# A change to a kernel

A Trainium2 kernel in raw Bass. Each change is traced through the code before it is run; then its result is given, and at the end why.

## The inputs

From the reference program:

~~~python
D_MODEL = 1024
BATCH = 1
SEQ = 512
DEPTH = 2
DEC_BATCH = 8
DEC_SEQ = 1
PAST_LEN = 4096
PAGE_SIZE = 128
D_MIX = D_MODEL
POOL_WIDTH = D_MIX // 4
POOL_WINDOWS = (2, 4, 8, 16)
POOL_GROUPS = len(POOL_WINDOWS)
POOL_GROUP_DIM = POOL_WIDTH // POOL_GROUPS
POOL_STATE = max(POOL_WINDOWS) - 1
MLSTM_WIDTH = D_MIX // 2
MLSTM_HEADS = 4
MLSTM_HEAD_DIM = MLSTM_WIDTH // MLSTM_HEADS
MLSTM_CHUNK = 128
GMLP_WIDTH = D_MIX // 4
GMLP_GROUPS = 4
GMLP_GROUP_DIM = GMLP_WIDTH // GMLP_GROUPS
GMLP_CHUNK = 128
D_IN = POOL_WIDTH + 4 * MLSTM_WIDTH + 2 * MLSTM_HEADS + 2 * GMLP_WIDTH
D_FF = 2816
N_EXPERTS = 8
TOP_K = 2
D_FF_EXPERT = 1408
PLE_DIM = 256
N_DENSE = (DEPTH + 1) // 2
N_MOE = DEPTH // 2
RMS_EPS = 1e-6
kernel_name = "hybrid_pool_mlstm_gmlp_decoder_step"
~~~

The reference program's inputs, by name, type and shape:

~~~text
x_prompt: float32 [1, 512, 1024]
x_sample: float32 [8, 1, 1024]
state_pool: float32 [2, 8, 15, 256]
state_mlstm_C: float32 [2, 8, 4, 128, 128]
state_mlstm_n: float32 [2, 8, 4, 128]
state_mlstm_m: float32 [2, 8, 4]
p_prompt: float32 [2, 1, 512, 256]
p_sample: float32 [2, 8, 1, 256]
norm_mix_pre: float32 [2, 1024]
norm_mix_post: float32 [2, 1024]
norm_ffn_pre: float32 [2, 1024]
norm_ffn_post: float32 [2, 1024]
norm_ple: float32 [2, 1024]
w_in: float32 [2, 1024, 2824]
pool_w: float32 [2, 4, 64, 64]
pool_scale: float32 [2, 256]
mlstm_b_i: float32 [2, 4]
mlstm_b_f: float32 [2, 4]
mlstm_norm_w: float32 [2, 512]
gmlp_norm_w: float32 [2, 256]
gmlp_ws: float32 [2, 4, 128, 128]
gmlp_bs: float32 [2, 4, 128]
w_out: float32 [2, 1024, 1024]
ffn_w_gate: float32 [1, 1024, 2816]
ffn_w_up: float32 [1, 1024, 2816]
ffn_w_down: float32 [1, 2816, 1024]
moe_router_w: float32 [1, 1024, 8]
moe_router_b: float32 [1, 8]
moe_w_gate: float32 [1, 8, 1024, 1408]
moe_w_up: float32 [1, 8, 1024, 1408]
moe_w_down: float32 [1, 8, 1408, 1024]
ple_w_gate: float32 [2, 1024, 1024]
ple_w_proj: float32 [2, 256, 1024]
~~~

## The kernel

This version passes the check below. Parts that the changes do not touch are left out, as marked.

~~~python
import concourse.bass as bass
from concourse import mybir
from contextlib import ExitStack
f32 = mybir.dt.float32
f32r = mybir.dt.float32r
u32 = mybir.dt.uint32
ACT = mybir.ActivationFunctionType
ALU = mybir.AluOpType
AXX = mybir.AxisListType.X
P = 128
DEPTH, DM, SEQ, NB = 2, 1024, 512, 8
TOK = SEQ + NB
HALF = TOK // 2
DC = DM // P
TT = SEQ // P
H, DH = 4, 128
NE, FS = 8, 1408
FCH = FS // P
KMAX = FCH
EPS = 1e-6
QS = float(DH) ** -0.5
# ... lines 22 to 27 left out
Z_POOL, Z_Q, Z_K, Z_V, Z_GV, Z_GU, Z_O = 0, 2, 3, 4, 14, 16, 18
E_AT = (0, 512, 896, 1152)
# ... lines 30 to 49 left out
def ple_base(L):
    return ffn_base(L) + SLICES[L] * (GU_P + DOWN_P)
# ... lines 52 to 55 left out
R_F, R_IG, R_M, R_EM, R_G, R_A = range(6)
C_ID, C_BLK, C_TRI, C_ONE, C_MEAN, C_MEANH, C_INVW, C_RC, C_VAL = 0, 128, 256, 384, 385, 386, 387, 389, 421
NCONST = C_VAL + 5
def build(nc, A, O):
    ctx = ExitStack()
    with ctx:
        def sb(name, shape, dt=f32):
            return ctx.enter_context(nc.sbuf_tensor(name, shape, dt))
        def sem(name):
            return ctx.enter_context(nc.semaphore(name))
        x = sb("x", [P, DC, TOK])
        with nc.sbuf_tensor("hx_lo_b", [P, 2, DM], f32r) as hx_lo_b, nc.sbuf_tensor("in0r", [P, 5, CAP], f32r) as in0r:
# ... lines 68 to 85 left out
        with nc.sbuf_tensor("h_hi", [P, DC, TOK], f32r) as h_hi, \
                nc.sbuf_tensor("h_lo", [P, DC, TOK], f32r) as h_lo:
            pass
        with nc.sbuf_tensor("y_hi", [P, DC, TOK], f32r) as y_hi, \
                nc.sbuf_tensor("y_lo", [P, DC, TOK], f32r) as y_lo:
            pass
        with nc.sbuf_tensor("htok", [P, 5, DM], f32) as htok:
            pass
        with nc.sbuf_tensor("dw", [P, 5, DM], f32r) as dw:
            pass
        with nc.sbuf_tensor("rows_raw", [P, 5, DM], f32), nc.sbuf_tensor("hx_lo_a", [P, 3, DM], f32r) as hx_lo_a:
            pass
        ra = sb("region_a", [P, 2 * DC * TOK])
        with nc.sbuf_tensor("gu", [P, FCH, TOK], f32) as gu, nc.sbuf_tensor("ring_more", [P, RING - 8, DM], f32) as ring_more:
            pass
        with nc.sbuf_tensor("rows", [H, 6, TOK], f32) as rows:
            pass
        with nc.sbuf_tensor("gu_hi", [P, FCH, TOK], f32r) as gu_hi, \
                nc.sbuf_tensor("gu_lo", [P, FCH, TOK], f32r) as gu_lo:
            pass
        with nc.sbuf_tensor("rows_back", [P, 4 * DM], f32), nc.sbuf_tensor("put7", [P, TOK], f32r) as put7, \
                nc.sbuf_tensor("put7x", [P, TOK], f32r) as put7x:
            pass
        with nc.sbuf_tensor("hx_hi", [P, 5, DM], f32r) as hx_hi:
            pass
        ry = sb("region_y", [P, 2 * DC * TOK])
        rb = sb("region_b", [P, 2 * (FCH - DC) * TOK])
        EXT = PST + SEQ
        with nc.sbuf_tensor("p_hi", [P, 2, TOK], f32r) as p_hi, \
                nc.sbuf_tensor("p_lo", [P, 2, TOK], f32r) as p_lo:
            pass
        rc = sb("region_c", [P, 2, 2, EXT])
        with nc.sbuf_tensor("wlo", [P, 4, KMAX * P], f32r) as wlo, nc.sbuf_tensor("whi", [P, 4, KMAX * P], f32r) as whi:
# ... lines 119 to 124 left out
        with nc.sbuf_tensor("ys1", [P, DM], f32) as ys1:
            pass
        with nc.sbuf_tensor("yhl", [P, 2, 2, P], f32r) as yhl, nc.sbuf_tensor("yxhl", [P, 2, 2, P], f32r) as yxhl:
# ... lines 128 to 167 left out
        def view(region, at, *shape):
            n = 1
            for s in shape:
                n *= s
            v = region[:, at:at + n]
            if len(shape) == 1:
                return v, at + n
            if len(shape) == 2:
                v = v.rearrange("p (a b) -> p a b", b=shape[1])
            if len(shape) == 3:
                v = v.rearrange("p (a b c) -> p a b c", b=shape[1], c=shape[2])
            return v, at + n
# ... lines 180 to 184 left out
        E, a = view(ry, a, E_AT[3] + P)
# ... lines 186 to 191 left out
        kws, a = view(ry, a, H, NB)
        dcs, a = view(ry, a, H, 3, NB)
        nT, a = view(ry, a, H, NB)
        nn, a = view(ry, a, H, NB)
        qn, a = view(ry, a, H, NB)
        numS, a = view(ry, a, H, NB)
# ... lines 198 to 209 stand in the diff
        in0, a = view(rb, a, 5, CAP)
        assert a <= 2 * (FCH - DC) * TOK
        hn_b, a = view(rb, spare_at, 2, TOK)
# ... lines 213 to 255 left out
        ident = const[:, C_ID:C_ID + P]
# ... lines 257 to 259 left out
        def bcol(c):
            return const[:, c:c + 1].to_broadcast([P, P])
        def pick(k, n, m=P):
            return const[0:k, n:n + 1].to_broadcast([k, m])
        def two(ap):
# ... lines 265 to 272 stand in the diff
        staged = [sem(f"staged{n}") for n in range(4)]
        hi_done, lo_done = sem("hi_done"), sem("lo_done")
        pe_slab = sem("pe_slab")
        pair_free = [sem("pair_free0"), sem("pair_free1")]
# ... lines 277 to 286 left out
        gate_act, gate_pool, gate_scan = (sem(s) for s in ("gate_act", "gate_pool", "gate_scan"))
        lay_in = sem("lay_in")
        m_out = sem("m_out")
# ... lines 290 to 293 left out
        st_k, st_den, st_d, st_num, st_mean, st_in, st_r, st_y = (
# ... lines 295 to 304 stand in the diff
        sig_o, y_hi_ok, y_ok = sem("sig_o"), sem("y_hi_ok"), sem("y_ok")
# ... lines 306 to 347 left out
        def head_of(n, at):
            h, rest = divmod(n - at, 3)
            return h if rest == 0 and 0 <= h < H else None
# ... lines 351 to 353 left out
        def _(sp):
# ... lines 355 to 420 left out
        def _(pool):
# ... lines 422 to 443 left out
            def add_x(N):
                for c in range(1, DC, 2):
                    pool.wait_ge(ut_ready, N * DC + c + 1)
                    pool.tensor_tensor(x[:, c], x[:, c], ut[:, 1], ALU.add).then_inc(x_pool, 1)
            for L in range(DEPTH):
# ... lines 449 to 455 left out
                for g in range(4):
                    o = 64 * (g % 2)
                    pool.dma_start(bdw[o:o + 64, g // 2, o:o + 64], A["pool_w"][L, g]).then_inc(lay_in, 16)
                    pool.dma_start(bsb[o:o + 64, g // 2, :], A["gmlp_bs"][L, g].partition_broadcast(64)).then_inc(lay_in, 16)
                if L:
                    pool.wait_ge(pair_free[1], ple_base(0) + 1)
# ... lines 462 to 464 left out
                for h in range(2):
                    pool.dma_start(Cb[:, h], A["state_C_t"][L, h]).then_inc(C_in[h], 16)
# ... lines 467 to 477 left out
                pool.tensor_tensor(tsm[:, :], rows[:, R_F, SEQ:TOK], m0[:, L, :], ALU.add).then_inc(gate_pool, 1)
                pool.wait_ge(gate_scan, L + 1)
                pool.tensor_tensor(rows[:, R_A, 0:SEQ], rows[:, R_IG, 0:SEQ], rows[:, R_G, 0:SEQ], ALU.subtract)
                pool.tensor_tensor(rows[:, R_A, SEQ:TOK], rows[:, R_IG, SEQ:TOK], rows[:, R_M, SEQ:TOK], ALU.subtract)
                pool.drain()
# ... lines 483 to 493 stand in the diff
                pool.memset(rc[:, :, :, 0:PST], 0.0)
                pool.tensor_copy(rc[:, 0, :, PST:EXT], z[:, Z_POOL:Z_POOL + 2, 0:SEQ])
                pool.drain()
                def window(g):
# ... lines 498 to 513 left out
                    if g == 3:
                        ins.then_inc(pool_win, 1)
# ... lines 516 to 521 stand in the diff
                    pool.wait_ge(cn_ready, H * L + h + 1)
                    pool.dma_start(O["new_C_sample"][L, h], Cb[:, h % 2]).then_inc(C_st, 16)
                for h in range(H):
                    hn = H * L + h
                    for i in range(TT):
                        n = TT * hn + i
                        pool.wait_ge(e_ready, n + 1)
# ... lines 529 to 531 left out
                        if i == 3:
                            masked.then_inc(e_mask, 1)
                        if i == 0:
                            pool.wait_ge(kv_ev, hn + 1)
                        if i == 0 and h:
                            pool.wait_ge(c_ready, hn)
                        if i == 3:
# ... lines 539 to 551 stand in the diff
                    pool.wait_ge(c_ev, hn + 1)
                    pool.dma_start(O["new_C_prompt"][L, 0, h], Cout[:, 0:P]).then_inc(c_out, 16)
                    pool.dma_start(O["new_n_prompt"][L, 0, h].rearrange("(k a) -> k a", a=1), Cout[:, P:P + 1]).then_inc(c_out, 16)
                    if 1 <= h < H - 1:
                        pool.wait_ge(C_st, 16 * hn)
                        pool.wait_ge(cq_done, hn)
                        pool.dma_start(Cb[:, (h + 1) % 2], A["state_C_t"][L, h + 1]).then_inc(C_in[(h + 1) % 2], 16)
# ... lines 559 to 563 left out
                for h in range(H - 1):
# ... lines 565 to 567 left out
                    pool.tensor_tensor(at, z[:, Z_Q + 3 * h, 0:SEQ], at, ALU.mult).then_inc(hy2, 1)
# ... lines 569 to 623 left out
        def _(pe):
            def mm(out, lhsT, rhs, start=True, stop=True):
                return nc.tensor.matmul(out, lhsT, rhs, start=start, stop=stop)
            def mean(N, c):
                pe.wait_ge(sq_ready, sq_at(N) + c + 1)
                if N in IN_FOUR:
                    for j in range(4):
                        last = mm(aux[32 * j:32 * (j + 1), 0, 0:QUART], const[:, C_MEAN:C_MEAN + 1].to_broadcast([P, 32]),
                                  sq[:, c % 4, QUART * j:QUART * (j + 1)], c == 0, c == DC - 1)
                else:
                    for a in range(2):
                        last = mm(aux[:, a, 0:HALF], bcol(C_MEAN), two(sq[:, c % 4])[:, a], c == 0, c == DC - 1)
                last.then_inc(sq_used, 1)
            def spread(N):
                pe.wait_ge(sq_ready, sq_at(N) + DC + 1)
                for j in range(4):
                    last = mm(aux[:, j // 2, QUART * (j % 2):QUART * (j % 2 + 1)], const[:, C_ID + 32 * j:C_ID + 32 * j + 1].to_broadcast([P, P]),
                              rn4[:, :])
                last.then_inc(rn_t, 1)
            def spread_behind(N):
                def ready(k):
                    if k == 2:
                        spread(N)
                return ready
# ... lines 648 to 665 left out
            def slab(q, par, s, kc, rhs_hi, rhs_lo, order=None, ready=None, out=None, frees=False):
                ks = range(kc) if order is None else order
                w = 2 * par + s
                pe.wait_ge(lo_done, q * 2 + (s + 1))
                if out is None:
                    out = lin[:, 2 * s:2 * s + 2]
                    if not (isinstance(q, int) and q == 0):
                        pe.wait_ge(pair_free[s], q)
                for k in ks:
                    whk, wlk = whi[:, w, k * P:(k + 1) * P], wlo[:, w, k * P:(k + 1) * P]
                    st, en = k == ks[0], k == ks[-1]
                    if ready is not None:
                        ready(k)
                    for a in range(2):
                        o = out[:, a, 0:HALF]
                        mm(o, whk, two(rhs_hi[:, k])[:, a], st, False)
                        mm(o, whk, two(rhs_lo[:, k])[:, a], False, False)
                    for a in range(2):
                        last = mm(out[:, a, 0:HALF], wlk, two(rhs_hi[:, k])[:, a], False, en)
                    if frees and not en:
                        last.then_inc(h_free, 1)
                last.then_inc(pe_slab, 1)
            def both(q, ready):
                pe.wait_ge(lo_done, q * 2 + 2)
                for s in range(2):
                    pe.wait_ge(pair_free[s], q)
                for k in range(DC):
                    ready(k)
                    for s in range(2):
                        w = 2 * (q % 2) + s
                        whk, wlk = whi[:, w, k * P:(k + 1) * P], wlo[:, w, k * P:(k + 1) * P]
                        for a in range(2):
                            o = lin[:, 2 * s + a, 0:HALF]
                            mm(o, whk, two(h_hi[:, k])[:, a], k == 0, False)
                            mm(o, whk, two(h_lo[:, k])[:, a], False, False)
                        for a in range(2):
# ... lines 702 to 717 stand in the diff
                        first = isinstance(i, int) and i == 0 and s == 0
                        slab(q, par, s, kc[s], *rhs[s], order, ready if first else None)
                        if first and after_first is not None:
# ... lines 721 to 724 left out
            def project_p(L, n):
                q, s, b = ple_base(L), n // 4, n % 2
                w = 2 * (q % 2) + s
                if n % 4 == 0:
                    pe.wait_ge(lo_done, q * 2 + s + 1)
                if n < 2:
                    pe.wait_ge(pair_free[b], q)
# ... lines 732 to 734 left out
                for k in range(2):
                    at = slice((2 * (n % 4) + k) * P, (2 * (n % 4) + k + 1) * P)
                    for a in range(2):
                        o = lin[:, 2 * b + a, 0:HALF]
                        mm(o, whi[:, w, at], two(p_hi[:, k])[:, a], k == 0, False)
                        mm(o, whi[:, w, at], two(p_lo[:, k])[:, a], False, False)
# ... lines 741 to 751 stand in the diff
                    for i in range(TT):
                        nc.tensor.transpose(aux[:, 2, i * H:(i + 1) * H], rows[:, R_A, i * P:(i + 1) * P], ident[0:H, 0:H])
                    for i in range(TT):
                        nc.tensor.transpose(aux[:, 2, (TT + i) * H:(TT + i + 1) * H], rows[:, R_EM, i * P:(i + 1) * P], ident[0:H, 0:H])
                    mm(aux[:, 2, 2 * TT * H:2 * TT * H + 3 * H * NB], const[0:H, C_ONE:C_ONE + 1].to_broadcast([H, P]),
                       rows[:, R_F, 0:3 * H * NB]).then_inc(acol_t, 1)
                h = head_of(n, 8)
                if h is not None:
                    hn = H * L + h
                    pe.wait_ge(w_ready, TT * (hn + 1))
# ... lines 762 to 766 left out
                if h is not None:
# ... lines 768 to 774 left out
                    for i in range(TT):
                        nc.tensor.transpose(aux[:, 1, i * P:(i + 1) * P], z[:, Z_V + 3 * h, i * P:(i + 1) * P], ident)
# ... lines 777 to 782 stand in the diff
                    pe.wait_ge(kv_ev, hn + 1)
# ... lines 784 to 798 stand in the diff
                    last.then_inc(nd_ready, 1)
                    pe.wait_ge(kw_ready, TT * (hn + 1))
# ... lines 801 to 814 stand in the diff
                        mm(aux[:, 1 + j, :], blk, gr[:, j, 0:SEQ])
# ... lines 816 to 844 left out
            for L in range(DEPTH):
# ... lines 846 to 869 left out
                if L:
# ... lines 871 to 902 left out
                    def first_slots_in():
                        for part in range(2):
                            for k in range(DC):
                                if part == 0 and k == DC - 1:
                                    pe.wait_ge(in0_ok, 2)
                                for t in range(5):
# ... lines 909 to 913 left out
                                    rows = hx_lo(t) if part else hx_hi[:, t]
# ... lines 915 to 1045 left out
                    def experts_by_all():
# ... lines 1047 to 1074 left out
                        for d in range(DC):
                            slab_all(NE - 1, 2 * FCH + d, d % 2, FCH + d // 2, FCH, lambda k: gu[:, k])
                            nc.tensor.transpose(aux[0:NE, 0, 0:NE], ident[0:NE, 0:NE], ident[0:NE, 0:NE]).then_inc(yx_t, 1)
                        for e in range(NE - 1):
                            pe.wait_ge(xs_in, e * 32 + 32)
                            for k in range(DC):
                                nc.tensor.transpose(aux[0:NE, k % 2, 0:NE], ident[0:NE, 0:NE], ident[0:NE, 0:NE]).then_inc(xg_t, 1)
                        nc.tensor.transpose(aux[0:NE, 0, 0:NE], ident[0:NE, 0:NE], ident[0:NE, 0:NE]).then_inc(put_t, 1)
                        for t in range(5):
                            nc.tensor.transpose(aux[0:NE, 0, 0:NE], ident[0:NE, 0:NE], ident[0:NE, 0:NE]).then_inc(cb_t, 1)
# ... lines 1085 to 1112 left out
                else:
                    project_p(1, 2)
                    pe.wait_ge(oh_acc, DC)
                    mean_of_sum(5 * L + 3)
                    for n in range(3, DC):
# ... lines 1118 to 1147 stand in the diff
        @block.scalar
        def _(act):
            def cp(out, in_, **k):
                return nc.scalar.activation(out, in_, ACT.Copy, **k)
            def split(q, par, s, kc):
                slot = 2 * par + s
                act.wait_ge(staged[slot], (q + (2 - par)) * 8)
                cp(whi[:, slot, 0:kc * P], wst[:, slot, 0:kc * P]).then_inc(hi_done, 1)
# ... lines 1156 to 1175 left out
            def root(N):
                act.wait_ge(sq_used, (N + 1) * DC)
                if N in IN_FOUR:
                    nc.scalar.activation(rn4[:, :], aux[:, 0, 0:QUART], ACT.Ln, bias=epsc[:, :])
                    act.drain()
                    nc.scalar.activation(rn4[:, :], rn4[:, :], ACT.Exp, scale=-0.5).then_inc(sq_ready, 1)
                    act.wait_ge(rn_t, IN_FOUR.index(N) + 1)
                    cp(two(rn), aux[:, 0:2, 0:HALF]).then_inc(r_ready, 1)
# ... lines 1184 to 1186 left out
                nc.scalar.activation(rn, rn, ACT.Exp, scale=-0.5).then_inc(r_ready, 1)
# ... lines 1188 to 1230 left out
            def mixers(L, n):
                if n == 0:
# ... lines 1233 to 1242 left out
                    nc.scalar.activation(rows[:, R_EM], rows[:, R_EM], ACT.Ln, bias=one[0:H]).then_inc(gate_act, 1)
                if n == 3:
                    act.wait_ge(gate_pool, 2 * L + 2)
# ... lines 1246 to 1253 left out
                if n == 4:
                    act.wait_ge(acol_t, L + 1)
                    cp(tcol[:, :, :], aux[:, 2, 0:2 * TT * H].rearrange("p (r n) -> p r n", r=2))
                    cp(dcs[:, :, :, :], aux[:, 2, 2 * TT * H:2 * TT * H + 3 * H * NB].rearrange("p (h r b) -> p h r b", r=3, b=NB)).then_inc(acol_ok, 1)
                h = head_of(n, 8)
                if h is not None:
                    act.wait_ge(hm, H * L + h + 1)
                    cp(z[:, Z_Q + 3 * h, 0:SEQ], aux[:, 0, :], scale=cols[:, 84 + 4 * L + h:85 + 4 * L + h]).then_inc(hr, 1)
                h = head_of(n, 5)
                if h is not None:
                    hn = H * L + h
                    act.wait_ge(kv_t, hn + 1)
                    if hn:
                        act.wait_ge(c_ready, hn)
                        act.wait_ge(kw_ready, TT * hn)
                    cp(vtok[:, :, 0:P], aux[:, 1, :].rearrange("p (i d) -> p i d", d=P))
# ... lines 1270 to 1278 stand in the diff
                    hn = H * L + h
                    act.wait_ge(nd_den, hn + 1)
# ... lines 1281 to 1284 left out
                    nc.scalar.activation(rms[:, :], rms[:, :], ACT.Exp, scale=-0.5).then_inc(sq_then_rms, 1)
                    act.wait_ge(c_ready, hn + 1)
                    if hn:
# ... lines 1288 to 1296 stand in the diff
                if n == 17:
                    z_in(act, L, Z_GV + 1)
                    for j in range(2):
# ... lines 1300 to 1307 stand in the diff
                        nc.scalar.activation(gr[:, j, 0:SEQ], aux[:, 1 + j, :], ACT.Ln, bias=epsc[:, :])
# ... lines 1309 to 1311 left out
                    for j in range(2):
                        nc.scalar.activation(gr[:, j], gr[:, j], ACT.Exp, scale=-0.5).then_inc(g_r, 1)
# ... lines 1314 to 1322 left out
                if n == 20:
# ... lines 1324 to 1330 left out
                    nc.scalar.activation(sqS[:, :, :], sqS[:, :, :], ACT.Exp, scale=-0.5).then_inc(st_r, 1)
# ... lines 1332 to 1618 left out
        def _(dve):
            def tt(out, a, b, op):
                return nc.vector.tensor_tensor(out, a, b, op)
            def stt(out, a, s, b, op0, op1):
                return nc.vector.scalar_tensor_tensor(out=out, in0=a, scalar=s, in1=b, op0=op0, op1=op1)
# ... lines 1624 to 1651 left out
            def low_h(N, w, c):
                dve.wait_ge(h_hi_ok, N * DC + c + 1)
                stt(h_lo[:, c], x[:, c], cols[:, w + c:w + c + 1], h_hi[:, c].bitcast(f32), ALU.mult, ALU.subtract).then_inc(h_ready, 1)
            def normed(N, w, h=None, sums=None):
                for c in range(DC + 2):
                    if h is not None and c >= 2:
                        low_h(*h, c - 2)
                    if c < DC:
                        if N or c >= 2:
                            dve.wait_ge((x_dve, x_pool)[c % 2], N * DC // 2 + c // 2)
                        stt(ut[:, c % 2], acc[:, c], cols[:, w + c:w + c + 1], rn, ALU.mult, ALU.mult).then_inc(ut_ready, 1)
                    if c % 2 and c < DC:
                        dve.wait_ge(ut_ready, N * DC + c)
                        tt(x[:, c - 1], x[:, c - 1], ut[:, 0], ALU.add).then_inc(x_dve, 1)
                    if sums is not None:
                        add_squares(sums, c - 2)
            def mixers(L, n):
                if n == 0:
                    dve.wait_ge(gates, L + 1)
                    tt(two(rows[:, R_IG]), aux[0:H, 2:4, 0:HALF], two(rn[0:H]), ALU.mult)
                    tt(two(rows[:, R_F]), aux[32:32 + H, 2:4, 0:HALF], two(rn[32:32 + H]), ALU.mult).then_inc(gates_in, 1)
                if n == 1:
                    dve.wait_ge(gate_pool, 2 * L + 1)
                    nc.vector.tensor_tensor_scan(rows[:, R_G, 0:SEQ], rows[:, R_F, 0:SEQ], rows[:, R_A, 0:SEQ], 0.0, ALU.add, ALU.add)
                    nc.vector.tensor_tensor_scan(rows[:, R_M, 0:SEQ], rows[:, R_F, 0:SEQ], rows[:, R_IG, 0:SEQ], 0.0, ALU.add, ALU.max)
                    tt(rows[:, R_M, SEQ:TOK], tsm[:, :], rows[:, R_IG, SEQ:TOK], ALU.max).then_inc(gate_scan, 1)
# ... lines 1678 to 1692 left out
                h = head_of(n, 6)
                if h is not None:
                    hn = H * L + h
# ... lines 1696 to 1710 stand in the diff
                    dve.wait_ge(nd_ready, hn + 1)
                    nc.vector.tensor_copy(pairs(den), nd[:, :, :, P]).then_inc(nd_den, 1)
                    dve.drain()
                    stt(pairs(dneg), pairs(den), -1.0, em_col[:, :, :, h], ALU.mult, ALU.max)
# ... lines 1715 to 1719 left out
                    nc.vector.tensor_reduce(rms[:, :], z[:, Z_K + 3 * h, 0:SEQ].rearrange("p (t d) -> p t d", d=P), AXX, ALU.add)
                    dve.drain()
                    stt(rms[:, :], rms[:, :], 1.0 / DH, den[:, :], ALU.mult, ALU.add).then_inc(ms_ok, 1)
# ... lines 1723 to 1739 stand in the diff
                    dve.drain()
                    tt(nn[:, :, :], nn[:, :, :], kws[:, :, :], ALU.add)
                    dve.drain()
                    tt(qn[:, :, :], z[:, Z_Q:Z_Q + 3 * H:3, SEQ:TOK], nn[:, :, :], ALU.mult).then_inc(st_k, 1)
# ... lines 1744 to 1750 left out
                if n == 18:
                    for j in range(2):
                        dve.wait_ge(g_r, 2 * L + j + 1)
                        stt(z[:, Z_GV + j], z[:, Z_GV + j], cols[:, 92 + 2 * L + j:93 + 2 * L + j], gr[:, j], ALU.mult, ALU.mult).then_inc(g_vn, 1)
                if n == 20:
                    dve.wait_ge(st_mean, L + 1)
                    stt(sqS[:, :, :], dS[:, :, :], EPS, aux[:, 0, 0:H * NB].rearrange("p (h b) -> p h b", b=NB),
                        ALU.mult, ALU.add).then_inc(st_in, 1)
# ... lines 1759 to 2124 left out
def kernel(**inputs):
# ... lines 2126 to 2136 left out
    for g, w in enumerate(WINDOWS):
        rows, j = slice(64 * (g % 2), 64 * (g % 2) + 64), g // 2
# ... lines 2139 to 2158 left out
    laid = {"shape_constants": const, "columns": columns.T,
            "x_t": tokens(inputs["x_prompt"], inputs["x_sample"]).reshape(DC, P, TOK).swapaxes(0, 1),
            "p_t": tokens(inputs["p_prompt"], inputs["p_sample"]).reshape(DEPTH, 2, P, TOK),
            "w_in_slabs": slabs(w_in[:, :, at]),
# ... lines 2163 to 2169 stand in the diff
            "moe_w_up": slabs(inputs["moe_w_up"]).reshape(NE * FCH, P, DM),
            "moe_w_down_last": slabs(np.asarray(inputs["moe_w_down"])[0, NE - 1])}
    for name in ("w_out", "ffn_w_gate", "ffn_w_up", "ple_w_gate"):
        laid[name] = slabs(inputs[name])
# ... lines 2174 to 2186 left out
    out["y_prompt"], out["y_sample"] = y[None, :SEQ], y[SEQ:, None]
    tail = out["pool_tail"].transpose(0, 3, 2, 1).reshape(DEPTH, PST + NB, 2 * P)
# ... lines 2189 to 2195 stand in the diff
        "y_prompt", "y_sample", "new_pool_prompt", "new_C_prompt", "new_n_prompt", "new_m_prompt",
        "new_pool_sample", "new_C_sample", "new_n_sample", "new_m_sample", "new_gmlp_v_sample"))
~~~

## The check

Each version is built for the chip and then run in the instruction-level simulator with its race detector on. The run must end, and the outputs must be finite and agree with the reference within bounds. A version can fail by a data race, a semaphore race, a deadlock, NaN or inf, wrong values, a read of memory that it has not written, or a refusal by the build. The simulator fills memory that was never written with NaN and refuses most reads of bytes that still belong to an earlier tile.

## Change 1, to the kernel above

~~~diff
--- before.py
+++ after.py
@@ -198,12 +198,14 @@
         sqS, a = view(ry, a, H, NB)
         dS, a = view(ry, a, H, NB)
         gsm, a = view(ry, a, 2, NB)
-        vs, a = view(ry, a, 2, P)
+        vws, a = view(ry, a, H, NB)
+        kq, a = view(ry, a, 2, P)
         assert a <= 2 * DC * TOK
         gr, a = view(ry, heads_at, 2, TOK)
         vnt, a = view(ry, heads_at, 2, TT, P)
         Cb, a = view(rb, 0, 2, NB, P)
         Ct, a = view(rb, a, NB, P)
+        kq_all, _ = view(ry, 0, 2, NB, P)
         assert a <= 2 * (FCH - DC) * TOK
         spare_at = FCH * TOK + (RING - 8) * DM - 2 * DC * TOK
         gs, a = view(rb, spare_at, FCH, CAP)
@@ -265,8 +267,7 @@
             return ap.rearrange("p (a b) -> p a b", b=HALF)
         xslot = nc.dram_tensor("xslot", (NSLOT, DM), f32).ap()
         yslot = nc.dram_tensor("yslot", (NBACK + 1, DM), f32).ap()
-        grows = nc.dram_tensor("grows", (DEPTH, H, SEQ), f32).ap()
-        vrows = nc.dram_tensor("vrows", (DEPTH, H, NB, DH), f32).ap()
+        kqrows = nc.dram_tensor("kqrows", (DEPTH, H, 2, NB, DH), f32).ap()
         lin = ctx.enter_context(nc.psum_tensor("lin", [P, 4, 512], f32))
         aux = ctx.enter_context(nc.psum_tensor("aux", [P, 4, 512], f32))
         nd = aux[:, 2:4, 0:2 * (P + 1)].rearrange("p a (b c) -> p a b c", c=P + 1)
@@ -295,10 +296,10 @@
             sem(s) for s in ("st_k", "st_den", "st_d", "st_num", "st_mean", "st_in", "st_r", "st_y"))
         C_in = [sem("C_in0"), sem("C_in1")]
         C_st = sem("C_st")
-        vs_ev, vs_st, ct_in, cn_ready, cq_done = (
-            sem(s) for s in ("vs_ev", "vs_st", "ct_in", "cn_ready", "cq_done"))
-        kv_t, kv_ev, g_st, g_in, e_ready, e_mask, s_ready, w_ready = (
-            sem(s) for s in ("kv_t", "kv_ev", "g_st", "g_in", "e_ready", "e_mask", "s_ready", "w_ready"))
+        kq_ev, kq_st, k_in, q_in, cn_ready, cq_done = (
+            sem(s) for s in ("kq_ev", "kq_st", "k_in", "q_in", "cn_ready", "cq_done"))
+        kv_t, kv_ev, gb_ready, e_ready, e_mask, s_ready, w_ready = (
+            sem(s) for s in ("kv_t", "kv_ev", "gb_ready", "e_ready", "e_mask", "s_ready", "w_ready"))
         nd_ready, nd_den, sq_then_rms, ms_ok, h_row, kw_ready, c_ready, c_ev, c_out = (
             sem(s) for s in ("nd_ready", "nd_den", "sq_then_rms", "ms_ok", "h_row", "kw_ready", "c_ready", "c_ev", "c_out"))
         hm, hr, hy2 = (sem(s) for s in ("hm", "hr", "hy2"))
@@ -483,11 +484,6 @@
                 pool.tensor_tensor(rows[:, R_G, 0:SEQ], rows[:, R_G, 0:SEQ], rows[:, R_M, 0:SEQ], ALU.subtract)
                 pool.tensor_tensor(rows[:, R_G, SEQ:TOK], tsm[:, :], rows[:, R_M, SEQ:TOK],
                                    ALU.subtract).then_inc(gate_pool, 1)
-                pool.wait_ge(gate_pool, 2 * L + 2)
-                pool.dma_start(grows[L], rows[:, R_G, 0:SEQ]).then_inc(g_st, 16)
-                pool.wait_ge(g_st, 16 * (L + 1))
-                for h in range(H):
-                    pool.dma_start(z[:, Z_O + h, 0:SEQ], grows[L, h].partition_broadcast(P)).then_inc(g_in, 16)
                 z_in(pool, L, 0)
                 z_in(pool, L, 1)
                 pool.dma_start(O["pool_tail"][L], z[:, Z_POOL:Z_POOL + 2, SEQ - PST:TOK]).then_inc(out_st, 16)
@@ -516,6 +512,7 @@
                     pool.drain()
                 window(0)
                 window(1)
+                pool.wait_ge(gate_pool, 2 * L + 2)
                 pool.dma_start(O["new_m_prompt"][L].rearrange("a h -> h a"), rows[:, R_M, SEQ - 1:SEQ]).then_inc(m_out, 16)
                 pool.dma_start(O["new_m_sample"][L].rearrange("b h -> h b"), rows[:, R_M, SEQ:TOK]).then_inc(m_out, 16)
                 def store_state(h):
@@ -539,13 +536,18 @@
                             pool.wait_ge(e_mask, hn + 1)
                         end = E_AT[i] + SEQ - P * i
                         pool.tensor_scalar(kw[:, i], ktok[:, i], E[:, end - 1:end], None, ALU.mult).then_inc(kw_ready, 1)
-                    pool.wait_ge(vs_ev, hn + 1)
-                    pool.dma_start(vrows[L, h], vs[0:NB, h % 2]).then_inc(vs_st, 16)
+                    pool.wait_ge(kq_ev, hn + 1)
+                    pool.dma_start(kqrows[L, h].rearrange("r b k -> b r k"), kq[0:NB]).then_inc(kq_st, 16)
                     if h:
                         store_state(h - 1)
-                    pool.wait_ge(vs_st, 16 * (hn + 1))
-                    pool.dma_start(Ct[:, :, :].rearrange("p b v -> p (b v)"),
-                                   vrows[L, h].rearrange("b v -> (b v)").partition_broadcast(P)).then_inc(ct_in, 16)
+                    pool.wait_ge(kq_st, 16 * (hn + 1))
+                    if h == 0:
+                        pool.wait_ge(m_out, 32 * (L + 1))
+                    if hn:
+                        pool.wait_ge(cq_done, hn)
+                    for r, landed in enumerate((k_in, q_in)):
+                        pool.dma_start(kq_all[:, r].rearrange("p b k -> p (b k)"),
+                                       kqrows[L, h, r].rearrange("b k -> (b k)").partition_broadcast(P)).then_inc(landed, 16)
                     if h < 2:
                         pool.drain()
                         window(2 + h)
@@ -702,16 +704,6 @@
                             last = mm(lin[:, 2 * s + a, 0:HALF], wlk, two(h_hi[:, k])[:, a], False, k == DC - 1)
                         if k == DC - 1:
                             last.then_inc(pe_slab, 1)
-            def chunk_of_slab(q, s, k, out):
-                w = 2 * (q % 2) + s
-                whk, wlk = whi[:, w, k * P:(k + 1) * P], wlo[:, w, k * P:(k + 1) * P]
-                for a in range(2):
-                    mm(out[:, a, 0:HALF], whk, two(h_hi[:, k])[:, a], k == 0, False)
-                    mm(out[:, a, 0:HALF], whk, two(h_lo[:, k])[:, a], False, False)
-                for a in range(2):
-                    last = mm(out[:, a, 0:HALF], wlk, two(h_hi[:, k])[:, a], False, k == DC - 1)
-                if k == DC - 1:
-                    last.then_inc(pe_slab, 1)
             def stream(base, pairs, kc, rhs, ready=None, after_slab=None, order=None, after_first=None, flat=False):
                 def body(q, i, par):
                     for s in range(2):
@@ -741,11 +733,6 @@
                     for a in range(2):
                         last = mm(lin[:, 2 * b + a, 0:HALF], wlo[:, w, at], two(p_hi[:, k])[:, a], False, k == 1)
                 last.then_inc(*((pe_slab, 1) if n % 4 == 3 else (pp_mm, 1)))
-            def read_state(L, h, out):
-                pe.wait_ge(cn_ready, H * L + h + 1)
-                for b in range(NB):
-                    last = mm(out[:, b:b + 1], Cb[:, h % 2, b], z[:, Z_Q + 3 * h, SEQ + b:SEQ + b + 1])
-                last.then_inc(cq_done, 1)
             def mixers(L, n):
                 if n == 4:
                     pe.wait_ge(gate_act, 2 * L + 2)
@@ -777,6 +764,7 @@
                     for i in range(TT):
                         last = nc.tensor.transpose(aux[:, 2, i * P:(i + 1) * P], z[:, Z_K + 3 * h, i * P:(i + 1) * P], ident)
                     last.then_inc(kv_t, 1)
+                    mm(aux[:, 3, :], pick(H, h), rows[:, R_G, 0:SEQ]).then_inc(gb_ready, 1)
                 h = head_of(n, 6)
                 if h is not None:
                     hn = H * L + h
@@ -784,15 +772,17 @@
                     if hn:
                         pe.wait_ge(hr, hn)
                     for i, o in enumerate((aux[:, 1, :], aux[:, 2, 0:384], aux[:, 0, 0:256], aux[:, 0, 256:384])):
+                        if i == 1:
+                            nc.tensor.transpose(aux[0:NB, 2, 384:512], z[:, Z_Q + 3 * h, SEQ:TOK], ident)
                         if i == 2:
-                            nc.tensor.transpose(aux[0:NB, 0, 384:512], z[:, Z_V + 3 * h, SEQ:TOK], ident)
+                            nc.tensor.transpose(aux[0:NB, 0, 384:512], z[:, Z_K + 3 * h, SEQ:TOK], ident)
                         mm(o, z[:, Z_K + 3 * h, i * P:(i + 1) * P], z[:, Z_Q + 3 * h, i * P:SEQ]).then_inc(s_ready, 1)
                 h = head_of(n, 7)
                 if h is not None:
                     hn = H * L + h
                     pe.wait_ge(e_ready, TT * (hn + 1))
                     for t in range(TT):
-                        pe.wait_ge(w_ready, TT * hn + max(t, 1) + 1)
+                        pe.wait_ge(w_ready, TT * hn + max(t, 2) + 1)
                         for i in range(t + 1):
                             at = E_AT[i] + (t - i) * P
                             last = mm(nd[:, t // 2, t % 2], E[:, at:at + P], vtok[:, i, :], i == 0, i == t)
@@ -801,14 +791,11 @@
                     for i in range(TT):
                         last = mm(aux[:, 1, 0:P + 1], kw[:, i], vtok[:, i, :], i == 0, i == TT - 1)
                     last.then_inc(c_ready, 1)
-                    if h:
-                        read_state(L, h - 1, aux[:, 1, 132:140])
                     if h == H - 1:
                         pe.wait_ge(st_k, L + 1)
                         mm(aux[:, 1, 144:144 + H * NB], bcol(C_ONE), qn.rearrange("p h b -> p (h b)")).then_inc(st_den, 1)
                 if n == 18:
                     pe.wait_ge(hr, H * (L + 1))
-                    read_state(L, H - 1, aux[:, 0, 0:NB])
                     pe.wait_ge(g_sq, 2 * L + 2)
                     pe.wait_ge(c_ev, H * (L + 1))
                     for j in range(2):
@@ -1118,30 +1105,12 @@
                         project_p(1, n)
                 chunk = new_h(2 * L + 2, 5 * L + 4)
                 def gate_ready(k):
-                    if 1 <= k <= 4:
+                    chunk(k)
+                    if L == 0 and 1 <= k <= 4:
                         project_p(0, k + 3)
-                    chunk(k)
-                def two_gates():
-                    q = ple_base(L) + 1
-                    pe.wait_ge(lo_done, q * 2 + 2)
-                    for k in range(DC):
-                        chunk(k)
-                        chunk_of_slab(q, 0, k, aux[:, 2:4])
-                        if k == 3:
-                            pe.wait_ge(pair_free[1], q)
-                        if k >= 3:
-                            chunk_of_slab(q, 1, k - 3, lin[:, 2:4])
-                    mean(5 * L + 4, DC - 1)
-                    for k in range(DC - 3, DC):
-                        if k == DC - 1:
-                            spread(5 * L + 4)
-                        chunk_of_slab(q, 1, k, lin[:, 2:4])
-                if L:
-                    two_gates()
-                for n in range(2 if L else 0, DC):
+                for n in range(DC):
                     q = ple_base(L) + 1 + n // 2
-                    slab(q, q % 2, n % 2, DC, h_hi, h_lo, None,
-                         gate_ready if n == 0 else spread_behind(5 * L + 4) if n == 1 else None,
+                    slab(q, q % 2, n % 2, DC, h_hi, h_lo, None, gate_ready if n == 0 else spread_behind(5 * L + 4) if n == 1 else None,
                          aux[:, 2:4] if n == 0 else None, L == 0 and n == DC - 1)
                     if n == 0:
                         mean(5 * L + 4, DC - 1)
@@ -1270,9 +1239,9 @@
                     if h == 0:
                         cp(vtok[:, :, P:P + 1], one.to_broadcast([P, TT]).rearrange("p (i a) -> p i a", a=1))
                     cp(ktok[:, :, :], aux[:, 2, :].rearrange("p (i d) -> p i d", d=P), scale=QS).then_inc(kv_ev, 1)
-                    act.wait_ge(g_in, 16 * H * (L + 1))
+                    act.wait_ge(gb_ready, hn + 1)
                     for i in range(TT):
-                        nc.scalar.activation(E[:, E_AT[i]:E_AT[i] + SEQ - i * P], z[:, Z_O + h, i * P:SEQ], ACT.Exp,
+                        nc.scalar.activation(E[:, E_AT[i]:E_AT[i] + SEQ - i * P], aux[:, 3, i * P:SEQ], ACT.Exp,
                                              bias=acol[:, i, h:h + 1]).then_inc(e_ready, 1)
                 h = head_of(n, 7)
                 if h is not None:
@@ -1288,9 +1257,6 @@
                         act.wait_ge(c_out, 32 * hn)
                     if h == H - 1:
                         act.wait_ge(st_den, L + 1)
-                    if h:
-                        act.wait_ge(cq_done, H * L + h)
-                        cp(numS[:, h - 1, :], aux[:, 1, 132:140])
                     if h == H - 1:
                         cp(dS[:, :, :], aux[:, 1, 144:144 + H * NB].rearrange("p (h b) -> p h b", b=NB)).then_inc(st_d, 1)
                     cp(Cout[:, :], aux[:, 1, 0:P + 1]).then_inc(c_ev, 1)
@@ -1300,8 +1266,6 @@
                         nc.scalar.activation(gr[:, j], z[:, Z_GV + j], ACT.Square).then_inc(g_sq, 1)
                 if n == 18:
                     act.wait_ge(cq_done, H * (L + 1))
-                    cp(numS[:, H - 1, :], aux[:, 0, 0:NB])
-                    act.drain()
                     nc.scalar.activation(sqS[:, :, :], numS[:, :, :], ACT.Square).then_inc(st_num, 1)
                     act.wait_ge(g_mean, L + 1)
                     for j in range(2):
@@ -1696,15 +1660,16 @@
                     for i, o in enumerate((aux[:, 1, :], aux[:, 2, 0:384], aux[:, 0, 0:256], aux[:, 0, 256:384])):
                         if i == 2:
                             dve.wait_ge(s_ready, TT * hn + TT)
-                            if hn >= 2:
-                                dve.wait_ge(vs_st, 16 * (hn - 1))
-                            nc.vector.tensor_copy(vs[0:NB, h % 2], aux[0:NB, 0, 384:512]).then_inc(vs_ev, 1)
+                            if hn:
+                                dve.wait_ge(kq_st, 16 * hn)
+                            nc.vector.tensor_copy(kq[0:NB], aux[0:NB, 0:3:2, 384:512]).then_inc(kq_ev, 1)
                         dve.wait_ge(kw_ready, TT * hn + i + 1)
                         if i < 2:
                             dve.wait_ge(s_ready, TT * hn + i + 1)
                         w = E[:, E_AT[i]:E_AT[i] + SEQ - i * P]
                         stt(w, o, QS, w, ALU.mult, ALU.mult).then_inc(w_ready, 1)
                     stt(kws[:, h, :], z[:, Z_K + 3 * h, SEQ:TOK], QS, dcs[:, h, 2, :], ALU.mult, ALU.mult)
+                    stt(vws[:, h, :], z[:, Z_V + 3 * h, SEQ:TOK], QS, dcs[:, h, 2, :], ALU.mult, ALU.mult)
                 h = head_of(n, 7)
                 if h is not None:
                     hn = H * L + h
@@ -1723,17 +1688,29 @@
                     dve.wait_ge(sq_then_rms, 2 * hn + 2)
                     tt(by_rows(h), nd[:, :, :, 0:P], rms[:, :].rearrange("p (a b c) -> p a b c", b=2, c=1).to_broadcast([P, 2, 2, P]),
                        ALU.mult).then_inc(h_row, 1)
+                def state_out(h):
+                    hn = H * L + h
+                    dve.wait_ge(q_in, 16 * (hn + 1))
+                    dve.drain()
+                    tt(Ct[:, :, :], Cb[:, h % 2], kq_all[:, 1], ALU.mult)
+                    dve.drain()
+                    nc.vector.tensor_reduce(numS[:, h, :], Ct[:, :, :], AXX, ALU.add).then_inc(cq_done, 1)
+                h = head_of(n, 9)
+                if h is not None and h < H - 1:
+                    state_out(h)
                 h = head_of(n, 8)
                 if h is not None:
                     hn = H * L + h
-                    dve.wait_ge(ct_in, 16 * (hn + 1))
+                    dve.wait_ge(k_in, 16 * (hn + 1))
                     dve.wait_ge(C_in[h % 2], 16 * (2 * L + h // 2 + 1))
                     old = Cb[:, h % 2]
                     across = [P, NB, P]
-                    tt(Ct[:, :, :], Ct[:, :, :], kws[:, h, :].rearrange("p (b a) -> p b a", a=1).to_broadcast(across), ALU.mult)
+                    tt(Ct[:, :, :], kq_all[:, 0], vws[:, h, :].rearrange("p (b a) -> p b a", a=1).to_broadcast(across), ALU.mult)
                     tt(old, old, dcs[:, h, 1, :].rearrange("p (b a) -> p b a", a=1).to_broadcast(across), ALU.mult)
                     dve.drain()
                     tt(old, old, Ct[:, :, :], ALU.add).then_inc(cn_ready, 1)
+                    if h == H - 1:
+                        state_out(h)
                 if n == 15:
                     z_in(dve, L, Z_K + 3 * (H - 1))
                     tt(nn[:, :, :], nT[:, :, :], dcs[:, :, 1, :], ALU.mult)
@@ -2163,7 +2140,7 @@
             "state_pool_t": np.moveaxis(np.asarray(inputs["state_pool"]).reshape(DEPTH, NB, PST, 2, P), 4, 1)
             .transpose(0, 1, 4, 2, 3).reshape(DEPTH, P, 2 * NB * PST),
             "state_n_t": np.asarray(inputs["state_mlstm_n"]).transpose(0, 3, 2, 1),
-            "state_C_t": np.asarray(inputs["state_mlstm_C"]).transpose(0, 2, 3, 1, 4),
+            "state_C_t": np.asarray(inputs["state_mlstm_C"]).transpose(0, 2, 4, 1, 3),
             "gmlp_ws_t": np.asarray(inputs["gmlp_ws"]).transpose(0, 3, 1, 2),
             "ffn_w_down": slabs(down.reshape(SLICES[0], FS, DM)),
             "moe_w_gate": slabs(inputs["moe_w_gate"]).reshape(NE * FCH, P, DM),
@@ -2189,7 +2166,7 @@
     out["new_pool_prompt"] = tail[:, None, :PST]
     old = out["new_pool_sample"]
     out["new_pool_sample"] = np.concatenate([old[:, :, :PST - 1], tail[:, PST:, None]], axis=2)
-    out["new_C_sample"] = out["new_C_sample"].transpose(0, 3, 1, 2, 4)
+    out["new_C_sample"] = out["new_C_sample"].transpose(0, 3, 1, 4, 2)
     out["new_n_sample"] = out["new_n_sample"].transpose(0, 3, 2, 1)
     out["new_gmlp_v_sample"] = out["new_gmlp_v_sample"].transpose(0, 3, 2, 1).reshape(DEPTH, NB, 1, 2 * P)
     return tuple(np.ascontiguousarray(out[name]) for name in (
~~~

### Trace

1. The hunks in order.
 - `vs` goes; `vws` [H,NB], `kq` [2,P] and `kq_all` at `ry` offset 0 arrive.
 - DRAM `grows`/`vrows` give way to `kqrows`. Semaphores `vs_*`, `ct_in`, `g_st`, `g_in` give way to `kq_ev`, `kq_st`, `k_in`, `q_in`, `gb_ready`.
 - Pool: the gate broadcast into `z` goes, `gate_pool` is waited before the m stores, k/q rows go out and return broadcast.
 - PE: `chunk_of_slab`, `read_state` and `two_gates` go; a `gb` matmul writes `aux` bank 3; Q and K sample transposes go to banks 2 and 0; the nd wait uses `max(t, 2)`; `gate_ready` swaps its two calls.
 - ACT: exp reads bank 3; the `numS` copies go.
 - DVE: `kq` copy, `vws`, `state_out`. Host: C transposed at both ends.

2. What lies under `kq_all`? It covers floats 0..2047 of `ry` on 128 partitions. `rows` [H,6,520] is allocated and released just before `ry` takes that base, so on partitions 0-3 R_F is 0..519, R_IG 520..1039, R_M 1040..1559, R_EM 1560..2079, R_G 2080..2599. R_G, which the new matmul reads for every head, lies outside. R_F and R_EM are last read by PE at n=4; the kq copy waits on `s_ready` from n=6, and PE completes matmuls in order (the Trainium skill, TensorE page). R_M is read by two DMAs of 16 each, and `pool.wait_ge(m_out, 32 * (L + 1))` stands before the first overwrite. Pool and DVE reads of R_IG precede `gate_pool`/`gate_act`. The views on lines 180-184 are left out; the view offsets that follow must already keep clear of live `rows`. Growth is 32 floats per partition.

3. Is R_G ready for `mm(aux[:, 3, :], pick(H, h), rows[:, R_G, 0:SEQ])`? PE waited `gate_act` 2L+2 at n=4, and ACT's n=3 block waits `gate_pool` 2L+2, whose last increment is Pool's R_G write. `pick(4,h)` is column h of the identity over four rows: lhsT [4,128], rhs [4,512], output 512 fp32, exactly one bank. It yields row h on all partitions, as the DRAM broadcast did.

4. Does bank 3 collide with anyone? `nd` occupies banks 2 and 3, columns 0..257. At n=5 (h=0) the earlier reader is DVE's gate read at n=0, behind `gates_in` and the gate chain. ACT reads bank 3 after `gb_ready` hn+1; PE's nd write at n=7 waits `e_ready` 4(hn+1), after all four exps. At n=8 head 1's `gb` follows head 0's `nd`. The last `nd` read carries `h_row`; head 0's transposes at the same n consume those rows, and the bank 2 transposes also require the `nd` readers finished. The exact waits at 762-774 are not printed, but `gb` comes after `kv_t` on an in-order PE. That closes it as far as the printed lines go.

5. Banks 0 and 2 at n=6. Order: bank 1 S; Q transpose to bank 2 columns 384:512, then S to 0:384; K transpose to bank 0, then S 0:256 and 256:384. None accumulates, so cleared written-bits do no harm. DVE's i=1 read waits `s_ready` 4hn+2, after both bank 2 writes. The copy `aux[0:NB, 0:3:2, 384:512]` waits 4hn+4. Now nd t=0 writes bank 2: would it collide with the copy? The copy precedes the i=2 `stt`, and PE waits `w_ready` 4hn+max(0,2)+1 = 4hn+3, that `stt`'s increment. VectorE is strict FIFO, so bank 2 is free; the i=3 read uses bank 0 only.

6. `kq` reuse: DVE waits `kq_st` 16·hn before overwriting, so hn=1 needs 16, hn=7 needs 112. Slot 0 is K, slot 1 Q; the `r b k -> b r k` store keeps that, and Pool waits 16(hn+1) before the broadcasts. `k_in` and `q_in` each have one DMA in flight, since the next pair waits `cq_done` hn.

7. Is there a cycle through `cq_done`? Head 1: Pool waits `cq_done` 1, from `state_out(0)` at DVE n=9. There DVE first runs head 1's n-6 part, which needs Pool's `kw_ready`; Pool issues kw before its kq waits. `q_in` 16 came from head 0. `store_state(0)` needs `cn_ready` 1 from n=8. Head 2: `cq_done` 2 from n=12, after the k update at n=11 with `k_in` 32. Head 3: `cq_done` 3 from n=15; then n=17 waits `k_in` 64 and runs `state_out(3)`. ACT's n=18 wait for 4 follows. L=1, h=0 waits 4, already reached. No cycle appears.

8. Cb lifetime: at h=1 Pool waits `C_st` 16·hn (state 0 stored) and `cq_done` hn (state 0 read) before loading head 2 into slot 0. h=2 does the same for slot 1.

9. Values. `Cb` is now [v, b, k]; update k[b,k]·(v·QS·dcs) + C·dcs. `state_out` multiplies by q over k and reduces X, leaving [P,NB] in `numS`. Input axes (0,2,4,1,3) give L,h,v,b,k; output (0,3,1,4,2) gives L,b,h,k,v. Correct. Drains stand between the update and `state_out`'s product, and between product and reduce.

10. `vws` reads `z` V samples: who orders this? `s_ready` follows PE's V transposes at n=5, and the former code read the same V sample columns on PE at that spot. `dcs` is needed by `kws` one line above. ACT's Square reads `numS` after `cq_done`, so the removed drain has no ACT writer left.

11. `two_gates` removed: L=1 now runs slab n=0 into `aux[:, 2:4]`, then n=1 with `pair_free[1]` ≥ q and the spread at k=2. `pe_slab` still rises once per slab and `h_free` stays L=0 only. For L=0 `chunk(k)` now precedes `project_p(0, k+3)`. Could the producer of chunk k need that projection evacuated first? The evacuation order on ACT and DVE is left out; nothing printed makes an h chunk wait on `pp_mm`, so a hang is only a residual risk.

12. No failure follows from the printed lines. The riskiest access is `kq_all` over live `rows`, closed by the `m_out` wait with R_G starting at 2080; the bank 2 copy is closed by `max(t, 2)`. The unseen evacuation order behind the swap leaves some doubt. A pass is forecast.

Verdict before the run: it passes the check (chance of passing: 80 in 100).

### Result

The version passed the check. It also gave the right result on a Trainium2 chip.

## Why change 1 passed

A near version failed with a data race:

~~~text
PsumBankConflict: PSUM bank conflict (core 0): PE WRITE(aux) and the earlier DVE READ(aux) both use PSUM bank 6, partitions 0-31, and nothing orders them: the earlier instruction is DVE instruction #41 and engine PE is only synchronized with DVE instructions through #40.
Prior Instruction I-15394 : DVE TensorCopy wait:S[s_ready]>=4 out=[dt.float32@region_y_set+8033:[[8320, 8], [1, 256]]] in=[dt.float32@aux_set+384:[[2048, 8], [1024, 2], [1, 128]]]  update:S[kq_ev]++1
[cut]
~~~

From that version to this one (the hunks that bear on the fault; 11 others are left out):

~~~diff
--- before.py
+++ after.py
@@ -797,5 +783,5 @@
                     pe.wait_ge(e_ready, TT * (hn + 1))
                     for t in range(TT):
-                        pe.wait_ge(w_ready, TT * hn + max(t, 1) + 1)
+                        pe.wait_ge(w_ready, TT * hn + max(t, 2) + 1)
                         for i in range(t + 1):
                             at = E_AT[i] + (t - i) * P
~~~

The tightest place is PSUM bank 2 of `aux`. The changed DVE copy reads `aux[0:NB, 0:3:2, 384:512]`, which is banks 0 and 2. At n=7 `nd[:, t // 2, t % 2]` for t=0 writes bank 2. DVE runs the i=0 `stt`, the i=1 `stt`, the copy, then the i=2 `stt`; only the `stt` increments `w_ready`. With `max(t, 2)` the first product waits for 4hn+3, which the i=2 `stt` posts behind the copy.

The near version waited with `max(t, 1)`, so t=0 passed at 4hn+2, posted by the i=1 `stt`, ahead of the copy. The message fits: DVE #41 is the TensorCopy reading from `aux_set+384` over two banks, PE is synchronized only through #40, and the conflict is in bank 6, partitions 0-31. `lin` has four banks and was allocated before `aux`, so bank 6 is likely `aux` bank 2. The PE write is not named; likely it is the t=0 product.

The kernel before the change had `max(t, 1)` too, but its copy read `aux[0:NB, 0, 384:512]`, bank 0 only, which `nd` never touches.

The deciding rule is in the Trainium skill's PSUM page and in the message: two engines on one bank and quadrant need an order, disjoint columns notwithstanding.

The trace in hindsight. The forecast was right, and step 5 decided it: it placed the copy ahead of the i=2 `stt` and recounted the wait as 4hn+3. 

Step 2 rested on left-out view offsets ("must already keep clear of live `rows`"). Step 3 leaned on a `gate_act` increment after ACT's n=3 wait that is not printed, and step 4 on unprinted waits before the head's transposes. Step 10 closed the `vws` read partly by what the former code did. The pass settles these for the check, and the correct chip run is consistent with them. It also settles step 11's open doubt: the `chunk(k)` and `project_p` swap does not hang.

To carry over. When a PSUM read is widened to a second bank, find the next access by another engine to that bank and count whether its wait is met, directly or through a chain of waits, by an increment on the widened read or on a later compute instruction or drain of the same engine, not by the instruction just before it.
